# A change to a kernel

A Trainium2 kernel in raw Bass. Each change is traced through the code before it is run; then its result is given, and at the end why.

## The inputs

From the reference program:

~~~python
D_MODEL = 1024
BATCH = 1
SEQ = 512
DEPTH = 2
GRID_W = 64
CTX_LEN = 256
EPS = 1e-6
F_GROUPS = 4
F_GROUP_DIM = D_MODEL // 16
F_WIDTH = F_GROUPS * F_GROUP_DIM
M_HEADS = 4
M_HEAD_DIM = 3 * D_MODEL // 32
M_WIDTH = M_HEADS * M_HEAD_DIM
M_CHUNK = 64
K_CONV = 5
A_HEADS = 4
A_NOPE = 64
A_ROPE = 32
A_V = 3 * D_MODEL // 32
A_WIDTH = A_HEADS * A_V
Q_LORA = D_MODEL // 4
KV_LORA = D_MODEL // 8
Q_BLOCK = 128
ROPE_THETA = 10000.0
MLP_HIDDEN = 4 * D_MODEL
IN_WIDTHS = (F_WIDTH, M_WIDTH, M_WIDTH, M_WIDTH, M_WIDTH, 4 * M_HEADS, Q_LORA, KV_LORA, A_ROPE)
IN_WIDTH = F_WIDTH + 4 * M_WIDTH + 4 * M_HEADS + Q_LORA + KV_LORA + A_ROPE
MIX_WIDTH = F_WIDTH + M_WIDTH + A_WIDTH
HEAD_DIM = 64
A_Q_HEADS = 8
A_KV_HEADS = 2
B_GROUPS = ((128, 1), (512, 4), (2048, 16))
B_HEADS = 4
N_B = len(B_GROUPS)
D_FF = 4 * D_MODEL
A_Q_W = A_Q_HEADS * HEAD_DIM
A_KV_W = A_KV_HEADS * HEAD_DIM
B_W = B_HEADS * HEAD_DIM
IN_W = sum(IN_SIZES)
_drawn_inputs = setup_inputs
def setup_inputs(seed=0):
    out = dict(first_inputs(seed))
    for name, value in second_inputs(seed + 1).items():
        if name != "x":
            out[name + "_2"] = value
    return out
def setup_inputs(seed=0):
    import zlib
    import numpy as np
    out = dict(_drawn_inputs(seed))
    spreads = {}
    factors = {'g_norm1': 8.0,
     'g_norm2': 4.667,
     'g_mlstm': 8.0,
     'g_q_norm': 8.0,
     'g_kv_norm': 8.0,
     'g_final': 3.007,
     'g_mix_2': 4.308,
     'q_norm_a_2': 8.0,
     'k_norm_a_2': 8.0,
     'q_norm_b_2': 8.0,
     'k_norm_b_2': 8.0}
    for name, (base, spread) in spreads.items():
        noise = np.random.default_rng([zlib.crc32(name.encode()), seed]).standard_normal(out[name].shape)
        drawn = base * np.exp(spread * noise) if base else spread * noise
        out[name] = __import__('jax').numpy.asarray(drawn.astype(out[name].dtype))
    for name, factor in factors.items():
        out[name] = (out[name] * factor).astype(out[name].dtype)
    return out
~~~

## The kernel

This version passes the check below. Parts that the changes do not touch are left out, as marked.

~~~python
from contextlib import ExitStack, contextmanager
import concourse.bass as bass
from concourse import mybir
P = 128
D = 1024
KC = D // P
S = 512
C = 256
T_ALL = S + C
NT = S // P
NTC = T_ALL // P
EPS = 1e-6
MH, MD = 4, 96
NOPE, ROPE, AV = 64, 32, 96
FG = 64
HID = 4096
GRP = 512
# ... lines 18 to 20 left out
PCOLS = 128
NEG = -1e30
PB, PG1, PG2, PGQ, PGKV, PBI, PBF, PCONV, PGM = 0, 48, 56, 64, 66, 67, 68, 69, 109
PQA, PKA, PQB = 64, 65, 66
MODT = 24
MASK_COLS = 2 * 448 + 2 * P
# ... lines 27 to 33 stand in the diff
ACT = mybir.ActivationFunctionType
AX = mybir.AxisListType
# ... lines 36 to 45 left out
    def next(self, key, k=1):
        self.count[key] = self.count.get(key, 0) + k
        return self._value(key)
    def now(self, key, more=0):
        return self._value(key) + more
# ... lines 51 to 68 left out
def segments(n):
    return [(0, S)] if n == S else [(0, S), (S, n)]
def program(nc, io, per_pass):
    with ExitStack() as ctx:
        def sb(name, shape, dt=F32):
            return ctx.enter_context(nc.sbuf_tensor(name, shape, dt))
        def sem(name):
            return ctx.enter_context(nc.semaphore(name))
        x = sb("x", [P, KC, T_ALL])
        h_hi = sb("h_hi", [P, KC, T_ALL], F32R)
        h_lo = sb("h_lo", [P, KC, T_ALL], F32R)
# ... lines 80 to 86 left out
        ones = sb("ones", [P, P])
        prm = sb("prm", [P, PCOLS])
        cact = sb("cact", [P, 4, KC, 2])
        mod = sb("mod", [P, 48, 2])
        gain = sb("gain", [P, 2, KC, 2])
        gfin = sb("gfin", [P, KC])
        eps = sb("eps", [P, 1])
        small = sb("small", [P, 80])
        mxg = sb("mxg", [P, 32])
        shift = sb("shift", [P, KC, 4], F32R)
        pp = [ctx.enter_context(nc.psum_tensor(f"pair{i}", [P, PAIR_COLS], F32)) for i in range(4)]
# ... lines 98 to 115 left out
        tile_used = sem("tile_used")
        job_act = sem("job_for_act")
        job_dve = sem("job_for_dve")
        pair_free = [sem(f"pair_free{i}") for i in range(4)]
# ... lines 120 to 122 left out
        own_dve = sem("own_dve")
# ... lines 124 to 126 left out
        mod_used = sem("mod_used")
        act_dve = sem("act_dve")
        act_pool = sem("act_pool")
        act_pe = sem("act_pe")
        dve_act = sem("dve_act")
# ... lines 132 to 143 left out
        rope_done = sem("rope_done")
# ... lines 145 to 157 left out
        h_ready = sem("h_chunk_ready")
# ... lines 159 to 164 stand in the diff
        fold_done = sem("first_fold_done")
# ... lines 166 to 189 left out
        fold_ring = [area(4 * T_ALL + i * S, 2, 256) for i in range(MOD_RING)]
        n_sq = [area(i * T_ALL, T_ALL) for i in range(2)]
# ... lines 192 to 197 stand in the diff
        f_v = area(1536, NTC, 512)
# ... lines 199 to 259 left out
        g_sq = [area(GR0 + i * S, S) for i in range(2)]
        g_qg = [area(GR0 + (2 + i) * S, S) for i in range(2)]
# ... lines 262 to 283 left out
        mx_f = [area(2 * KC * S + i * S, S) for i in range(4)]
# ... lines 285 to 290 stand in the diff
        c_rd = [small[:, 44:50], small[:, 50:56]]
        c_ss = small[:, 56:62]
        c_rr = small[:, 62:68]
        def bank(b):
            return pp[b // 2][:, (b % 2) * S:(b % 2 + 1) * S]
# ... lines 296 to 318 left out
        def dil_mask(n):
            at, k = ((0, 448), (448, 448), (896, P), (896 + P, P))[n]
# ... lines 321 to 329 left out
        def up_pairs(layer):
# ... lines 331 to 336 stand in the diff
            if j < 6:
# ... lines 338 to 395 left out
        def _(pe):
# ... lines 397 to 407 left out
            def take_pair(p):
                pe.wait_ge(pair_free[p], t.next(pair_free[p]))
            def pair_read(p):
                pe.wait_ge(pair_free[p], t.now(pair_free[p], 1))
            def tile():
                slot = t.tile % 2
                t.tile += 1
                pe.wait_ge(w_lo_done, t.next("w_pe") + 2)
                return w_hi[slot], w_lo[slot]
# ... lines 417 to 429 left out
            def first_jobs(w, outs, n, signals):
                for k in range(KC):
                    h_wait(k)
                    for c, out in enumerate(outs):
# ... lines 434 to 437 left out
                        if k == KC - 1:
                            mm.then_inc(signals[c], 1)
            def shift_products(w, p, k):
                for c in range(2):
                    cols = slice(k * 256 + c * P, k * 256 + (c + 1) * P)
                    pe.matmul(pp[p][:, 4 * c:4 * c + 4], w[0][:, cols], shift[:, k, :], start=(k == c == 0), stop=False,
                              skip_group_check=True)
# ... lines 445 to 451 stand in the diff
                    for c, out in enumerate(outs):
                        for i, (a, r) in enumerate(((w[0], his), (w[0], los), (w[1], his))):
                            for m, (v, lo, hi, _) in enumerate(r):
                                first = k == 0 and i == 0
# ... lines 456 to 480 stand in the diff
                    mm = pe.matmul(out, a, b, start=first, stop=last)
# ... lines 482 to 484 left out
            def folded_products(tiles, i, s, sums, vectors):
                for c in range(2):
                    for v in range(vectors):
                        out = pp[3][:, bass.ds(i * (4 * tiles) + (S + s * 4 + c * 2 + v), 3 - vectors)]
                        mm = pe.matmul(out, sums[:, v, c * P:(c + 1) * P], ones[:, 0:3 - vectors], start=True, stop=True)
                return mm
# ... lines 491 to 523 left out
            def norm(n):
                barrier()
                pe.wait_ge(dve_pe, t.next(dve_pe))
                plain_job(0, [(pp[0][:, a:b], ones[:], n_acc[:, a:b], True, False) for a, b in segments(n)], None)
                pe.wait_ge(last_sq, t.next(last_sq))
                for a, b in segments(n):
                    mm = pe.matmul(pp[0][:, a:b], ones[:], n_sq[1][:, a:b], start=False, stop=True)
                mm.then_inc(job_act, 1)
            def norm_mod():
                take_pair(3)
                for ti in range(14, 18):
                    out = pp[2][0:2, ti % 4 * 256:(ti % 4 + 1) * 256] if ti < 16 else \
                        pp[3][0:2, (ti - 16) * 256:(ti - 15) * 256]
                    mod_row(ti, (2, 3, 4, 2)[ti - 14], out)
# ... lines 538 to 550 left out
            def first_down(w, n):
                def part(c, ks):
# ... lines 553 to 560 left out
                for c in range(2):
                    take_pair(c + 1)
# ... lines 563 to 576 stand in the diff
                        feature_job(w, KC, P, c * P, P, 256, H, n, p, tile_used if c else job_act,
                                    h_wait if first_group and c == 0 else None)
                for half in range(2):
                    w = tile()
                    if half == 0:
                        first_down(w, n)
# ... lines 583 to 602 stand in the diff
                    turn(3, rows_first, 8)
# ... lines 604 to 825 left out
            def bank_product(w, c0, width, slot, signal, k_wait=None):
# ... lines 827 to 834 left out
            def bank_rope(slot, sq, qg):
                pair_read(slot)
                take_pair(2)
# ... lines 838 to 846 stand in the diff
                    for k in ks:
                        for n, (a, b) in enumerate(passes(w, H)):
                            mm = pe.matmul(bank(1), a[:, k * 256 + P:(k + 1) * 256], b[:, k, 0:S],
# ... lines 850 to 882 left out
                def outputs(s):
# ... lines 884 to 887 left out
                    for kv in range(2):
                        mm = pe.matmul(bank(4 + 2 * (j % 2) + kv), g_va[kv][:, c, :], g_p[s % 3][:, kv, :],
                                       start=(c == 0), stop=(c == NT - 1))
# ... lines 891 to 901 stand in the diff
                t.next(rope_done)
                early, late = range(2), range(2, NT)
                maxima(0, early)
# ... lines 905 to 1071 left out
            def gates():
# ... lines 1073 to 1079 left out
                for _ in range(4):
                    w = tile()
                    for c in range(2):
# ... lines 1083 to 1089 left out
                        mm.then_inc(tile_used if c else job_dve, 1)
# ... lines 1091 to 1093 left out
                for i in range(1, 4):
                    w = tile()
                    for c in range(2):
# ... lines 1097 to 1115 stand in the diff
            barrier()
        @block.scalar
        def _(act):
# ... lines 1119 to 1126 left out
            def finish(ins, *signals):
                ins.then_inc(own_act, 1)
                act.wait_ge(own_act, t.next(own_act))
                for s in signals:
                    act.sem_inc(s, 1)
            def split():
                slot = t.tile % 2
                t.tile += 1
                act.wait_ge(raw_in[slot], t.next(raw_in[slot], 16))
                act.wait_ge(tile_used, t.next("split"))
                act.activation(w_hi[slot][:], raw[slot][:], ACT.Copy).then_inc(w_hi_done, 1)
            def job(last=False):
                if last:
                    act.wait_ge(tile_used, t.now("split", 1))
                else:
                    act.wait_ge(job_act, t.next(job_act))
# ... lines 1143 to 1180 left out
            def late_rows():
                act.wait_ge(mod_used, MOD_FIRST + 18)
                fourier_constants()
                act.wait_ge(rows_turned, 3)
                finish(act.activation(rows_first, pp[2][0:2, :], ACT.Copy), pair_free[2], rows_in)
                finish(act.activation(rows_last, pp[3][0:2, 0:S], ACT.Copy), pair_free[3], rows_in)
            def square(j, n):
                act.wait_ge(x_done, t.next(x_done))
                act.wait_ge(sq_free, t.next(sq_free))
                act.activation(n_sq[j % 2][:, 0:n], x[:, j, 0:n], ACT.Square).then_inc(act_dve if j < KC - 1 else last_sq, 1)
            def shift_high(which):
                act.activation(shift[:, :, 0:2], mod[:, 24 * which:24 * which + 8, :], ACT.Copy).then_inc(act_dve, 1)
            def raw_square(j, n, p):
                act.wait_ge(x_done, t.next(x_done))
                act.sem_inc(pair_free[p], 1)
                act.wait_ge(sq_free, t.next(sq_free))
                act.activation(n_sq[j % 2][:, 0:n], x[:, j, 0:n], ACT.Square).then_inc(act_pool if j < KC - 1 else last_sq, 1)
            def raw_high(j, n, which, spread):
# ... lines 1199 to 1224 stand in the diff
                    return
                finish(act.activation(n_r[:, 0:n], pp[0][:, 0:n], ACT.Ln, bias=eps[:, 0:1], scale=1.0 / D), pair_free[0])
                act.activation(n_r[:, 0:n], n_r[:, 0:n], ACT.Exp, scale=-0.5).then_inc(act_dve, 1)
                for j in range(KC):
                    act.wait_ge(dve_act, t.next(dve_act))
                    for s, (a, b) in enumerate(segments(n)):
                        ins = act.activation(h_hi[:, j, a:b], n_t[j % 4][:, a:b], ACT.Identity,
                                             bias=mod[:, 24 * which + j, s:s + 1])
                    ins.then_inc(act_dve, 1)
            def mlp(n, layer):
# ... lines 1235 to 1237 left out
                def group(i, last, first=False):
# ... lines 1239 to 1241 left out
                    for half in range(2):
# ... lines 1243 to 1252 left out
                        for c in range(2):
# ... lines 1254 to 1257 left out
                            act.activation(u_hi[:, 2 * half + c, 0:n], m_r[c][:, 0:n], ACT.Square).then_inc(hid_hi, 1)
                    for half in range(2):
                        split()
                        if half:
# ... lines 1262 to 1268 stand in the diff
                    act.dma_start(prm[:], io["prm"][layer + 1]).then_inc(const_in["prm"], 16)
                    for s in range(MOD_RING):
                        load_ring(0, s)
                group(0, False, True)
                with t.loop(HID // GRP - 2, f"mlp{layer}") as i:
                    group(i + 1, False)
# ... lines 1275 to 1283 stand in the diff
                    job()
                    act.activation(u_hi[:, c, 0:n], pp[c][:, 0:n], ACT.Copy).then_inc(act_dve, 1)
# ... lines 1286 to 1376 left out
                            act.wait_ge(tile_used, t.now("split", 2 if h + 1 < MH else 1))
# ... lines 1378 to 1474 left out
            def rope_scaled(slot, col, qg, sq):
                act.wait_ge(rope_done, t.next(rope_done))
                act.activation(qg, bank(slot), ACT.Copy, scale=prm[:, col:col + 1]).then_inc(act_pool, 1)
                act.activation(sq, bank(slot), ACT.Square).then_inc(pair_free[slot], 1)
# ... lines 1479 to 1487 stand in the diff
                def by_feature():
                    job(last=True)
                    act.activation(g_vt, bank(1), ACT.Copy).then_inc(pair_free[1], 1)
                def turned():
                    job()
# ... lines 1493 to 1501 stand in the diff
                rope_root(g_r[1])
                scaled(3, 1, True)
# ... lines 1504 to 1514 left out
                def sums(j):
# ... lines 1516 to 1647 left out
            act.dma_start(small[:, 0:64], io["cv"]).then_inc(const_in["start"], 16)
            act.dma_start(ident[:], io["ident"]).then_inc(const_in["start"], 16)
            act.dma_start(gfin[:], io["gfin"]).then_inc(const_in["start"], 16)
# ... lines 1651 to 1673 stand in the diff
        def _(dve):
# ... lines 1675 to 1679 left out
            dve.sem_inc(rope_done, 2)
# ... lines 1681 to 1689 left out
            def finish(ins, *signals):
                ins.then_inc(own_dve, 1)
                dve.wait_ge(own_dve, t.next(own_dve))
                for s in signals:
                    dve.sem_inc(s, 1)
            def split():
                slot = t.tile % 2
                t.tile += 1
                t.next("split")
                dve.wait_ge(w_hi_done, t.next(w_hi_done))
                dve.tensor_tensor(w_lo[slot][:], raw[slot][:], w_hi[slot][:].bitcast(F32), ALU.subtract)\
                   .then_inc(w_lo_done, 1)
            def job(last=False):
                if last:
                    dve.wait_ge(tile_used, t.now("split", 1))
                else:
                    dve.wait_ge(job_dve, t.next(job_dve))
            def heard(k=1):
                dve.wait_ge(act_dve, t.next(act_dve, k))
# ... lines 1709 to 1711 left out
            def raw_low(j, n, which, spread):
                heard()
                for (v, a, b, s), (h, _, _, _) in zip(raw_pieces(u6_lo, h_lo, j, n, spread),
# ... lines 1715 to 1731 stand in the diff
                                                   x[:, j, a:b], ALU.mult, ALU.add)
# ... lines 1733 to 1769 left out
            def first_mod():
# ... lines 1771 to 1793 left out
                dve.wait_ge(const_in["prm"], t.next("prm", 16))
                dve.wait_ge(rows_turned, 3)
                set_half(0, PG1)
            def set_half(which, col):
                at = 24 * which
                finish(dve.tensor_tensor(mod[:, at:at + 24, :],
                                         pp[3][:, S + 48 * which:S + 48 * which + 48].rearrange("p (a b) -> p a b", b=2),
# ... lines 1801 to 1823 stand in the diff
                        add_square(j, n)
                barrier()
                heard()
                if which is None:
                    for j in range(KC):
# ... lines 1829 to 1847 stand in the diff
                t.next(h_ready, KC)
# ... lines 1849 to 1854 stand in the diff
            def mlp(n, layer):
                def ring_fold(s):
                    if layer < 3:
                        dve.wait_ge(mod_used, t.next(mod_used) + MOD_FIRST - MOD_RING)
                        fold(layer + 1, s, mod_ring[s], fold_ring[s], 2 if layer == 0 else 1, mod_folded)
                def group(last, first=False):
                    for half in range(2):
                        if first and half == 0:
                            first_hidden(n, layer)
# ... lines 1864 to 1893 stand in the diff
                for i in range(n // P):
# ... lines 1895 to 2021 left out
            def mla(n):
# ... lines 2023 to 2026 left out
                R, X = slice(64, 96), slice(96, 128)
# ... lines 2028 to 2115 left out
                for i in range(2):
                    if i:
# ... lines 2118 to 2124 stand in the diff
                finish(dve.tensor_tensor(tm, bank(3), b_sin, ALU.mult), pair_free[3])
                dve.wait_ge(pool_dve, t.next(pool_dve))
                finish(dve.tensor_tensor(tm, tm, qc, ALU.add))
                heard()
# ... lines 2129 to 2135 stand in the diff
                def maxima(j, part=range(NT)):
                    for i in part:
# ... lines 2138 to 2144 stand in the diff
                rope(2)
                split()
                early, late = range(2), range(2, NT)
# ... lines 2148 to 2201 left out
                def scaled(pr):
                    heard()
                    finish(dve.reciprocal(d_sum, d_sum))
                    dve.tensor_tensor(d_y[pr][0:64], halves(bank(6)[0:64, :]), d_sum[0:64], ALU.mult)
                    finish(dve.tensor_tensor(d_y[pr][64:128], halves(bank(7)[64:128, :]), d_sum[64:128], ALU.mult),
                           dl_out_free, *([dve_act] if pr else []))
# ... lines 2208 to 2251 left out
            def gates():
# ... lines 2253 to 2256 left out
                for i in range(4):
                    split()
                    for c in range(2):
# ... lines 2260 to 2266 left out
                        dve.tensor_tensor(h_lo[:, j, 0:S], a, H32[:, j, 0:S], ALU.subtract).then_inc(h_ready, 1)
                for i in range(4):
# ... lines 2269 to 2294 stand in the diff
        def _(pool):
# ... lines 2296 to 2302 left out
            def norm(n):
                barrier()
            def add_squares(n):
# ... lines 2306 to 2351 left out
            def mla():
                barrier()
                R = slice(64, 96)
# ... lines 2355 to 2360 left out
            def rope_cos(part, qg, qc):
                for i in part:
                    pool.wait_ge(act_pool, t.next(act_pool))
                    pool.wait_ge(rope_done, t.next(rope_done))
                    pool.tensor_tensor(qc[i % 2], qg[i % 2], b_cos, ALU.mult).then_inc(pool_dve, 1)
# ... lines 2366 to 2381 stand in the diff
                rope_cos(range(5), g_qg, g_qc)
# ... lines 2383 to 2385 left out
                pool.memset(d_v[:, :, :, 64:128], 1.0)
# ... lines 2387 to 2392 stand in the diff
    k = w.shape[0] // rows
# ... lines 2394 to 2489 left out
    row, col = np.arange(S) // 64, np.arange(S) % 64
# ... lines 2491 to 2508 left out
        for half in range(2):
# ... lines 2510 to 2529 left out
    prm = np.zeros((4, P, PCOLS), f4)
# ... lines 2531 to 2534 left out
        first = l < 2
# ... lines 2536 to 2566 left out
    out.update(prm=prm, cv=np.ascontiguousarray(cv.transpose(1, 0, 2, 3).reshape(P, -1)), modw=modw, headw=headw)
# ... lines 2568 to 2586 left out
~~~

## The check

Each version is built for the chip and then run in the instruction-level simulator with its race detector on. The run must end, and the outputs must be finite and agree with the reference within bounds. A version can fail by a data race, a semaphore race, a deadlock, NaN or inf, wrong values, a read of memory that it has not written, or a refusal by the build. The simulator fills memory that was never written with NaN and refuses most reads of bytes that still belong to an earlier tile.

## Change 1, to the kernel above

~~~diff
--- before.py
+++ after.py
@@ -27,7 +27,7 @@
 MOD_FIRST, MOD_RING = 6, 3
 MOD_EARLY, MOD_NORM, MOD_FOLD = 14, 4, 6
 ARENA = 15360
-N_PHASES = 1 + 2 * 4 + 1 + 2 * 1 + 1
+N_PHASES = 1 + 4 + 3 + 1 + 1 + 1
 F32 = mybir.dt.float32
 F32R = mybir.dt.float32r
 ALU = mybir.AluOpType
@@ -159,6 +159,8 @@
         x_split = sem("raw_chunk_split")
         raw_used = sem("raw_chunk_used")
         acc_ready = sem("squares_added")
+        shift_done = sem("shift_products_done")
+        first_out = sem("first_tile_times_root")
         gates_in = sem("gates_in_sbuf")
         last_sq = sem("last_square")
         mod_folded = sem("mod_folded")
@@ -192,6 +194,9 @@
         n_acc = area(2 * T_ALL, T_ALL)
         n_r = area(3 * T_ALL, T_ALL)
         n_t = [area((4 + i) * T_ALL, T_ALL) for i in range(4)]
+        late_t = [area(15 * T_ALL + i * T_ALL, T_ALL) for i in range(4)]
+        late_r = area(19 * T_ALL, T_ALL)
+        late_y = [area(12 * T_ALL + i * S, S) for i in range(2)]
         m_r = [area((8 + i) * T_ALL, T_ALL) for i in range(2)]
         m_f = [area((10 + i) * T_ALL, T_ALL) for i in range(2)]
         f_pf = area(0, 2, T_ALL)
@@ -285,6 +290,7 @@
         g_mx = mxg[:].rearrange("p (a b) -> p a b", b=8)
         shift32 = shift[:].bitcast(F32)
         bias = small[:, 68:72].rearrange("p (a b) -> p a b", b=2)
+        scaled_bias = small[:, 72:74]
         cvec = small[:, 0:64].rearrange("p (a b c) -> p a b c", b=KC, c=2)
         c_den = small[:, 32:38]
         c_mx = small[:, 38:44]
@@ -331,6 +337,10 @@
             return ((0, 1), (2, 0)) if layer < 2 else ((2, 3), (1, 0))
         def sum_pairs(layer):
             return (2, 3) if layer < 2 else (1, 0)
+        def sum_places(layer, n):
+            return [(sum_pairs(layer)[0], a, a, b) for a, b in segments(n)]
+        def tail_places(n):
+            return [(3, 0, 0, S)] + ([(2, S, S, n)] if n > S else [])
         def raw_pieces(t6, th, j, n, spread):
             if not spread:
                 return [(th[:, j, a:b], a, b, s) for s, (a, b) in enumerate(segments(n))]
@@ -445,7 +455,8 @@
                     mm = pe.matmul(pp[p][:, 4 * c:4 * c + 2], w[1][:, cols], shift[:, k, 0:2], start=False,
                                    stop=(k == KC - 1), skip_group_check=True)
                 return mm
-            def raw_first_jobs(w, outs, n, spread, sum_pair, shift_pair, signals):
+            def raw_first_jobs(w, outs, n, spread, sums, shift_pair, signals):
+                sum_pair = sums[0][0]
                 for k in range(KC):
                     pe.wait_ge(x_split, t.next(x_split))
                     his, los = (raw_pieces(t6, th, k, n, spread) for t6, th in ((u6_hi, h_hi), (u6_lo, h_lo)))
@@ -456,25 +467,25 @@
                                 mm = pe.matmul(out[:, lo:hi], a[:, k * 256 + c * P:k * 256 + (c + 1) * P], v,
                                                start=first,
                                                stop=(k == KC - 1 and i == 2 and (not spread or m == len(r) - 1)))
-                        if k == KC - 1 and c == 0:
-                            mm.then_inc(signals[0], 1)
-                    mm.then_inc(raw_used, 1)
+                        if k == KC - 1:
+                            mm.then_inc(signals[c], 1)
+                    if k < KC - 1:
+                        mm.then_inc(raw_used, 1)
                     if k == 1:
                         pe.wait_ge(acc_ready, t.next(acc_ready))
                         take_pair(sum_pair)
-                        for a, b in segments(n):
-                            pe.matmul(pp[sum_pair][:, a:b], ones[:], n_acc[:, a:b], start=True, stop=False)
+                        take_pair(shift_pair)
+                        for p, at, a, b in sums:
+                            pe.matmul(pp[p][:, at:at + b - a], ones[:], n_acc[:, a:b], start=True, stop=False)
                         pe.wait_ge(last_sq, t.next(last_sq))
-                        for a, b in segments(n):
-                            mm = pe.matmul(pp[sum_pair][:, a:b], ones[:], n_sq[1][:, a:b], start=False, stop=True)
+                        for p, at, a, b in sums:
+                            mm = pe.matmul(pp[p][:, at:at + b - a], ones[:], n_sq[1][:, a:b], start=False, stop=True)
                         mm.then_inc(job_act, 1)
-                    if k == 2:
-                        take_pair(shift_pair)
-                        for before in range(2):
-                            shift_products(w, shift_pair, before)
-                    if k > 1:
-                        mm = shift_products(w, shift_pair, k)
-                mm.then_inc(signals[1], 1)
+                    if 2 <= k < 6:
+                        for part in (2 * k - 4, 2 * k - 3):
+                            mm = shift_products(w, shift_pair, part)
+                        if k == 5:
+                            mm.then_inc(shift_done, 1)
             def plain_job(p, parts, signal):
                 take_pair(p)
                 for out, a, b, first, last in parts:
@@ -563,14 +574,19 @@
                     part(c, range(3))
                 for c in range(2):
                     part(c, (3,)).then_inc(job_dve, 1)
-            def mlp_group(n, layer, i, first_group):
+            def mlp_group(n, layer, i, first_group, last=False):
+                def folds():
+                    for s in range(MOD_RING):
+                        pe.wait_ge(mod_folded, t.next(mod_folded) + MOD_RING)
+                        folded_products(MOD_RING, i, s, fold_ring[s], 2 if layer == 0 else 1).then_inc(mod_used, 1)
                 for half in range(2):
                     w = tile()
                     if first_group and half == 0:
                         a, b = up_pairs(layer)[0]
                         take_pair(a)
                         take_pair(b)
-                        raw_first_jobs(w, (pp[a], pp[b]), n, layer > 1, *sum_pairs(layer), (job_dve, tile_used))
+                        raw_first_jobs(w, (pp[a], pp[b]), n, layer > 1, sum_places(layer, n), sum_pairs(layer)[1],
+                                       (job_dve, tile_used))
                         continue
                     for c in range(2):
                         p = up_pairs(layer)[1][c] if first_group else (2 * half + c) % 3
@@ -583,20 +599,24 @@
                     for c in range(2 if half == 0 else 0, 4):
                         feature_job(w, 4, P, c * P, P, 512, U, n, (4 * half + c + 1) % 3,
                                     tile_used if c == 3 else job_dve)
-                if layer < 3:
-                    for s in range(MOD_RING):
-                        pe.wait_ge(mod_folded, t.next(mod_folded) + MOD_RING)
-                        folded_products(MOD_RING, i, s, fold_ring[s], 2 if layer == 0 else 1).then_inc(mod_used, 1)
+                        if last and layer < 3 and half and c == 0:
+                            folds()
+                if layer < 3 and not last:
+                    folds()
             def mlp(n, layer):
                 mlp_group(n, layer, 0, True)
                 with t.loop(HID // GRP - 2, f"mlp{layer}") as i:
                     mlp_group(n, layer, i + 1, False)
-                mlp_group(n, layer, HID // GRP - 1, False)
+                mlp_group(n, layer, HID // GRP - 1, False, True)
             def fourier(n):
                 w = tile()
                 take_pair(0)
                 take_pair(1)
-                first_jobs(w, (pp[0], pp[1]), n, (job_act, tile_used))
+                if n == S:
+                    raw_first_jobs(w, (pp[0], pp[1]), S, False, tail_places(T_ALL), 2, (job_dve, tile_used))
+                    t.next(h_ready, KC)
+                else:
+                    first_jobs(w, (pp[0], pp[1]), n, (job_act, tile_used))
                 pair_read(0)
                 pair_read(1)
                 if n > S:
@@ -838,9 +858,7 @@
                 pe.matmul(bank(2), b_blk, sq, start=True, stop=True).then_inc(job_act, 1)
                 take_pair(3)
                 pe.matmul(bank(3), b_perm, qg, start=True, stop=True).then_inc(job_dve, 1)
-            def gqa():
-                for p in range(4):
-                    pair_read(p)
+            def gqa(layer):
                 def by_feature(w, ks):
                     if 0 in ks:
                         take_pair(1)
@@ -891,11 +909,16 @@
                     mm.then_inc(st_used, 1)
                 take_pair(0)
                 take_pair(1)
-                first_jobs(tile(), (bank(0), bank(1)), S, (job_act, tile_used))
+                if layer == 3:
+                    raw_first_jobs(tile(), (bank(0), bank(1)), S, False, tail_places(S), 2, (job_dve, tile_used))
+                else:
+                    first_jobs(tile(), (bank(0), bank(1)), S, (job_act, tile_used))
+                for p in range(2, 4):
+                    pair_read(p)
                 pe.wait_ge(const_in["gqa"], t.next("gqa", 16))
                 bank_rope(0, g_sq[0], g_qg[0])
                 w = tile()
-                bank_product(w, 0, 256, 0, job_act)
+                bank_product(w, 0, 256, 0, job_act, h_wait if layer == 3 else None)
                 bank_rope(1, g_sq[1], g_qg[1])
                 bank_product(w, P, 256, 1, tile_used)
                 bank_rope(0, g_sq[0], g_qg[0])
@@ -1097,19 +1120,19 @@
                         feature_job(w, KC, P, c * P, P, 256, H, S, (2 * i + c + 2) % 4, tile_used if c else job_dve)
             barrier()
             first_mod()
+            norm(T_ALL)
+            norm_mod()
             for layer in range(2):
                 n = T_ALL if layer == 0 else S
-                norm(T_ALL)
-                if layer == 0:
-                    norm_mod()
                 fourier(n)
                 mlstm(n)
                 mla(n)
                 mlp(n, layer)
             norm(S)
             for layer in range(2, 4):
-                norm(S)
-                gqa()
+                if layer == 2:
+                    norm(S)
+                gqa(layer)
                 dilated()
                 gates()
                 mlp(S, layer)
@@ -1199,26 +1222,30 @@
                 for v, a, b, s in raw_pieces(u6_hi, h_hi, j, n, spread):
                     ins = act.activation(v, x[:, j, a:b], ACT.Copy, scale=gain[:, which, j, s:s + 1])
                 ins.then_inc(act_dve, 1)
-            def raw_norm(n, which, sum_pair):
+            def raw_norm(n, which, places, r, ring, first=None):
                 split()
                 job()
-                finish(act.activation(n_r[:, 0:n], pp[sum_pair][:, 0:n], ACT.Ln, bias=eps[:, 0:1], scale=1.0 / D),
-                       pair_free[sum_pair])
-                act.activation(n_r[:, 0:n], n_r[:, 0:n], ACT.Exp, scale=-0.5).then_inc(act_dve, 1)
+                for p, at, a, b in places:
+                    ins = act.activation(r[:, a:b], pp[p][:, at:at + b - a], ACT.Ln, bias=eps[:, 0:1], scale=1.0 / D)
+                finish(ins, pair_free[places[0][0]])
+                act.activation(r[:, 0:n], r[:, 0:n], ACT.Exp, scale=-0.5).then_inc(act_dve, 1)
                 for j in range(KC):
+                    if first and j == 5:
+                        first()
                     act.wait_ge(dve_act, t.next(dve_act))
-                    act.wait_ge(raw_used, t.next(raw_used))
+                    if j < KC - 1:
+                        act.wait_ge(raw_used, t.next(raw_used))
+                    else:
+                        act.wait_ge(tile_used, t.now("split", 1))
                     for s, (a, b) in enumerate(segments(n)):
-                        ins = act.activation(h_hi[:, j, a:b], n_t[j % 4][:, a:b], ACT.Identity,
+                        ins = act.activation(h_hi[:, j, a:b], ring[j % 4][:, a:b], ACT.Identity,
                                              bias=mod[:, 24 * which + j, s:s + 1])
                     ins.then_inc(act_dve, 1)
-            def norm(n, which=None, fresh=False, early=None):
+            def norm(n, which=None, fresh=False):
                 if fresh:
                     for j in range(KC):
                         square(j, n)
                 barrier()
-                if early:
-                    early()
                 job()
                 if which is None:
                     rsqrt_mean(n_r[:, 0:n], pp[0][:, 0:n], D, 0)
@@ -1262,7 +1289,15 @@
                             load(0)
                             load(1)
                             load(2)
-                        if last and layer < 3:
+                        if last and layer in (0, 2):
+                            if half == 0:
+                                shift_high(0)
+                            for c in range(4):
+                                raw_square(4 * half + c, n, (4 * half + c + 1) % 3)
+                                raw_high(4 * half + c, S, 0, False)
+                                if layer == 0 and half == c == 0:
+                                    fourier_constants()
+                        elif last and layer == 1:
                             for c in range(4):
                                 square(4 * half + c, n)
                 if layer < 3:
@@ -1275,9 +1310,15 @@
                 group(HID // GRP - 1, True)
             def fourier_constants():
                 act.dma_start(arena[:, 8 * T_ALL:8 * T_ALL + F_CONST], io["fconst"]).then_inc(const_in["fourier"], 16)
+            def first_features():
+                for c in range(2):
+                    act.wait_ge(first_out, t.next(first_out))
+                    act.activation(f_pf[:, c, 0:S], f_pf[:, c, 0:S], ACT.Identity, bias=bias[:, c, 0:1])\
+                       .then_inc(pair_free[c], 1)
             def fourier(n):
-                split()
-                for c in range(2):
+                if n > S:
+                    split()
+                for c in range(2 if n > S else 0):
                     job(last=c == 1)
                     act.activation(f_pf[:, c, 0:n], pp[c][:, 0:n], ACT.Copy).then_inc(pair_free[c], 1)
                 for c in range(2):
@@ -1479,9 +1520,21 @@
             def rope_root(out):
                 job()
                 rsqrt_mean(out, bank(2), 64, 2)
-            def gqa():
+            def gqa_tables():
                 act.dma_start(arena[:, 0:B0], io["brope"][0]).then_inc(const_in["gqa"], 16)
                 act.activation(g_sel, ident[:], ACT.Copy)
+            def first_rope():
+                gqa_tables()
+                for i in range(2):
+                    act.wait_ge(first_out, t.next(first_out))
+                    act.wait_ge(rope_done, t.next(rope_done))
+                    col = PKA if i == 0 else PQA
+                    act.activation(g_qg[i], late_y[i], ACT.Identity, bias=scaled_bias[:, i:i + 1],
+                                   scale=prm[:, col:col + 1]).then_inc(act_pool, 1)
+                    act.activation(g_sq[i], late_y[i], ACT.Square, bias=bias[:, i, 0:1]).then_inc(pair_free[i], 1)
+            def gqa(layer):
+                if layer == 2:
+                    gqa_tables()
                 def scaled(i, slot, last):
                     job(last=last)
                     rope_scaled(slot, PKA if i == 0 else PQA, g_qg[i % 2], g_sq[i % 2])
@@ -1493,9 +1546,10 @@
                     src = bank(1).rearrange("p (a b) -> p a b", b=P)
                     act.activation(g_va[0][:, :, 0:64], src[:, :, 0:64], ACT.Copy)
                     act.activation(g_va[1][:, :, 64:128], src[:, :, 64:128], ACT.Copy).then_inc(pair_free[1], 1)
-                split()
-                scaled(0, 0, False)
-                scaled(1, 1, True)
+                if layer == 2:
+                    split()
+                    scaled(0, 0, False)
+                    scaled(1, 1, True)
                 rope_root(g_r[0])
                 split()
                 scaled(2, 0, False)
@@ -1651,23 +1705,27 @@
             barrier()
             first_mod()
             split()
+            norm(T_ALL, 0)
+            late_rows()
             for layer in range(2):
                 n = T_ALL if layer == 0 else S
-                norm(T_ALL, 0, early=fourier_constants if layer else None)
-                if layer == 0:
-                    late_rows()
+                if layer:
+                    raw_norm(T_ALL, 0, tail_places(T_ALL), late_r, late_t, first_features)
                 fourier(n)
                 mlstm(n)
                 mla(n, layer)
-                raw_norm(n, 1, sum_pairs(layer)[0])
+                raw_norm(n, 1, sum_places(layer, n), n_r, n_t)
                 mlp(n, layer)
             norm(S)
             for layer in range(2, 4):
-                norm(S, 0, fresh=layer == 2)
-                gqa()
+                if layer == 2:
+                    norm(S, 0, fresh=True)
+                else:
+                    raw_norm(S, 0, tail_places(S), late_r, late_t, first_rope)
+                gqa(layer)
                 dilated()
                 gates()
-                raw_norm(S, 1, sum_pairs(layer)[0])
+                raw_norm(S, 1, sum_places(layer, S), n_r, n_t)
                 mlp(S, layer)
             barrier()
         @block.vector
@@ -1715,17 +1773,17 @@
                                                       raw_pieces(U632, H32, j, n, spread)):
                     ins = dve.scalar_tensor_tensor(v, x[:, j, a:b], gain[:, which, j, s:s + 1], h, ALU.mult, ALU.subtract)
                 ins.then_inc(x_split, 1)
-            def raw_residual(j, n, p, which, spread):
+            def raw_residual(j, n, p, gate_col, which, raw_n, spread):
                 for s, (a, b) in enumerate(segments(n)):
-                    ins = dve.scalar_tensor_tensor(x[:, j, a:b], pp[p][:, a:b], mod[:, 16 + j, s:s + 1], x[:, j, a:b],
+                    ins = dve.scalar_tensor_tensor(x[:, j, a:b], pp[p][:, a:b], mod[:, gate_col + j, s:s + 1], x[:, j, a:b],
                                                    ALU.mult, ALU.add)
                 ins.then_inc(x_done, 1)
                 if j == 0:
                     shift_low(which)
                 else:
-                    raw_low(j - 1, n, which, spread)
+                    raw_low(j - 1, raw_n, which, spread)
                 if j == KC - 1:
-                    raw_low(j, n, which, spread)
+                    raw_low(j, raw_n, which, spread)
             def residual(j, n, p, which, squares=False):
                 for s, (a, b) in enumerate(segments(n)):
                     ins = dve.scalar_tensor_tensor(x[:, j, a:b], pp[p][:, a:b], mod[:, 16 + 24 * which + j, s:s + 1],
@@ -1801,23 +1859,42 @@
                                          prm[:, PB + at:PB + at + 24].unsqueeze(2).to_broadcast([P, 24, 2]), ALU.add))
                 dve.scalar_tensor_tensor(gain[:, which], mod[:, at + 8:at + 16, :], 1.0,
                                          prm[:, col:col + 8].unsqueeze(2).to_broadcast([P, 8, 2]), ALU.add, ALU.mult)
-            def set_mod():
+            def folded_by(k):
+                dve.wait_ge(mod_used, t.now(mod_used) + k)
+            def second_half_mod():
+                folded_by(MOD_FIRST)
+                set_half(1, PG2)
+            def next_half_mod():
                 dve.wait_ge(const_in["prm"], t.next("prm", 16))
-                dve.wait_ge(mod_used, t.now(mod_used) + MOD_FIRST)
+                folded_by(MOD_FIRST)
                 set_half(0, PG1)
-                set_half(1, PG2)
-            def raw_norm(n, which):
+            def raw_norm(n, which, r, ring, first=None):
                 split()
                 heard()
-                chunks(n, which)
+                chunks(n, which, r, ring, first)
+            def shift_sum(p):
+                dve.wait_ge(shift_done, t.next(shift_done))
+                both = pp[p][:, 0:8].rearrange("p (c h s) -> p c s h", c=2, h=2)
+                finish(dve.tensor_reduce(bias, both, AX.X, ALU.add), pair_free[p])
             def first_hidden(n, layer):
                 (p, q), shift_pair = up_pairs(layer)[0], sum_pairs(layer)[1]
+                shift_sum(shift_pair)
                 job()
-                finish(dve.tensor_tensor(m_r[0][:, 0:n], pp[p][:, 0:n], n_r[:, 0:n], ALU.mult), pair_free[p])
+                finish(dve.tensor_tensor(m_r[0][:, 0:n], pp[p][:, 0:n], n_r[:, 0:n], ALU.mult), pair_free[p], dve_act)
                 job(last=True)
-                both = pp[shift_pair][:, 0:8].rearrange("p (c h s) -> p c s h", c=2, h=2)
-                finish(dve.tensor_reduce(bias, both, AX.X, ALU.add), pair_free[shift_pair], dve_act)
                 finish(dve.tensor_tensor(m_r[1][:, 0:n], pp[q][:, 0:n], n_r[:, 0:n], ALU.mult), pair_free[q], dve_act)
+            def first_features():
+                shift_sum(2)
+                for c in range(2):
+                    job(last=c == 1)
+                    dve.tensor_tensor(f_pf[:, c, 0:S], pp[c][:, 0:S], late_r[:, 0:S], ALU.mult).then_inc(first_out, 1)
+            def first_rope():
+                shift_sum(2)
+                for c, col in enumerate((PKA, PQA)):
+                    dve.tensor_tensor(scaled_bias[:, c:c + 1], bias[:, c, 0:1], prm[:, col:col + 1], ALU.mult)
+                for c in range(2):
+                    job(last=c == 1)
+                    dve.tensor_tensor(late_y[c], bank(c), late_r[:, 0:S], ALU.mult).then_inc(first_out, 1)
             def norm(n, which=None, fresh=False):
                 if fresh:
                     for j in range(KC):
@@ -1829,19 +1906,19 @@
                         finish(dve.scalar_tensor_tensor(x[:, j, 0:n], x[:, j, 0:n], gfin[:, j:j + 1], n_r[:, 0:n],
                                                         ALU.mult, ALU.mult), x_done)
                     return
-                chunks(n, which)
-            def chunks(n, which):
+                chunks(n, which, n_r, n_t, None)
+            def chunks(n, which, r, ring, first):
                 def scaled(j):
                     if j >= 4:
                         dve.wait_ge(h_ready, t.now(h_ready) - (KC - j + 3))
                     for s, (a, b) in enumerate(segments(n)):
-                        ins = dve.scalar_tensor_tensor(n_t[j % 4][:, a:b], x[:, j, a:b], gain[:, which, j, s:s + 1],
-                                                       n_r[:, a:b], ALU.mult, ALU.mult)
+                        ins = dve.scalar_tensor_tensor(ring[j % 4][:, a:b], x[:, j, a:b], gain[:, which, j, s:s + 1],
+                                                       r[:, a:b], ALU.mult, ALU.mult)
                     ins.then_inc(dve_act, 1)
                 def low(j):
                     heard()
                     for s, (a, b) in enumerate(segments(n)):
-                        ins = dve.scalar_tensor_tensor(h_lo[:, j, a:b], n_t[j % 4][:, a:b],
+                        ins = dve.scalar_tensor_tensor(h_lo[:, j, a:b], ring[j % 4][:, a:b],
                                                        mod[:, 24 * which + j, s:s + 1], H32[:, j, a:b],
                                                        ALU.add, ALU.subtract)
                     ins.then_inc(h_ready, 1)
@@ -1849,6 +1926,8 @@
                 scaled(0)
                 scaled(1)
                 for j in range(KC):
+                    if first and j == 5:
+                        first()
                     low(j)
                     if j + 2 < KC:
                         scaled(j + 2)
@@ -1864,30 +1943,38 @@
                         else:
                             split()
                         for c in range(2):
-                            if half and c == 0 and not first:
+                            if half and c == 0 and not first and not last:
                                 ring_fold(0)
                             dve.wait_ge(hid_hi, t.next(hid_hi))
                             dve.wait_ge(hid_full, t.next(hid_full) + 2)
                             dve.tensor_tensor(u_lo[:, 2 * half + c, 0:n], m_f[c][:, 0:n], U32[:, 2 * half + c, 0:n],
                                               ALU.subtract).then_inc(hid_lo, 1)
+                            if last and layer < 3 and 2 * half + c:
+                                if half == 0:
+                                    next_half_mod()
+                                ring_fold(2 * half + c - 1)
                     if first:
                         ring_fold(0)
                     for half in range(2):
                         split()
                         for c in range(4):
                             job(last=c == 3)
-                            residual(4 * half + c, n, (4 * half + c + 1) % 3, 1, last and layer < 3)
-                            if c == 1:
+                            j, p = 4 * half + c, (4 * half + c + 1) % 3
+                            if last and layer in (0, 2):
+                                raw_residual(j, n, p, 40, 0, S, False)
+                            else:
+                                residual(j, n, p, 1, last and layer < 3)
+                            if c == 1 and not last:
                                 ring_fold(1 + half)
                 group(False, True)
                 with t.loop(HID // GRP - 2, f"mlp{layer}"):
                     group(False)
                 group(True)
-                if layer < 3:
-                    set_mod()
+                if layer == 1:
+                    second_half_mod()
             def fourier(n):
-                split()
                 if n > S:
+                    split()
                     dve.wait_ge(rows_turned, 5)
                     dve.wait_ge(fold_used, MOD_FOLD)
                     set_half(1, PG2)
@@ -2118,7 +2205,7 @@
                         split()
                     for c in range(4):
                         job(last=c == 3)
-                        raw_residual(j, n, c, 1, False)
+                        raw_residual(j, n, c, 16, 1, n, False)
                         j += 1
             def bank_rope(tm, qc, root, hi, lo, source, back):
                 job()
@@ -2129,7 +2216,7 @@
                 finish(dve.tensor_tensor(tm, tm, root, ALU.mult))
                 finish(dve.tensor_copy(hi, source))
                 finish(dve.tensor_tensor(lo, source, back, ALU.subtract), rope_done)
-            def gqa():
+            def gqa(layer):
                 def rope(i):
                     hi, lo = (g_kh, g_kl) if i == 0 else (g_qh[:, i - 1, :], g_ql[:, i - 1, :])
                     bank_rope(g_tm, g_qc[i % 2], g_r[i % 2], hi, lo, g_tm, hi.bitcast(F32))
@@ -2138,7 +2225,8 @@
                         dve.wait_ge(max_scores, t.next(max_scores))
                         src = pp[2 + i % 2][:].rearrange("p (a b) -> p a b", b=S)
                         dve.tensor_reduce(g_mx[:, i, 2 * j:2 * j + 2], src, AX.X, ALU.max).then_inc(max_done, 1)
-                split()
+                if layer == 2:
+                    split()
                 rope(0)
                 split()
                 rope(1)
@@ -2269,26 +2357,33 @@
                     split()
                     for c in range(2):
                         job(last=c == 1)
-                        raw_residual(2 * i + c, S, (2 * i + c + 2) % 4, 1, True)
+                        raw_residual(2 * i + c, S, (2 * i + c + 2) % 4, 16, 1, S, True)
             dve.wait_ge(const_in["start"], 48)
             barrier()
             first_mod()
             split()
+            norm(T_ALL, 0)
             for layer in range(2):
                 n = T_ALL if layer == 0 else S
-                norm(T_ALL, 0)
+                if layer:
+                    raw_norm(T_ALL, 0, late_r, late_t, first_features)
+                    second_half_mod()
                 fourier(n)
                 mlstm(n)
                 mla(n)
-                raw_norm(n, 1)
+                raw_norm(n, 1, n_r, n_t)
                 mlp(n, layer)
             norm(S)
             for layer in range(2, 4):
-                norm(S, 0, fresh=layer == 2)
-                gqa()
+                if layer == 2:
+                    norm(S, 0, fresh=True)
+                else:
+                    raw_norm(S, 0, late_r, late_t, first_rope)
+                    second_half_mod()
+                gqa(layer)
                 dilated()
                 gates()
-                raw_norm(S, 1)
+                raw_norm(S, 1, n_r, n_t)
                 mlp(S, layer)
             barrier()
         @block.gpsimd
@@ -2366,16 +2461,19 @@
             pool.memset(ones[:], 1.0)
             pool.memset(eps[:], EPS)
             barrier()
+            norm(T_ALL)
             for layer in range(2):
                 n = T_ALL if layer == 0 else S
-                norm(T_ALL)
                 mlstm(n)
                 mla()
                 add_squares(n)
                 mlp(n, layer)
+                if layer == 0:
+                    add_squares(T_ALL)
             barrier()
             for layer in range(2, 4):
-                norm(S)
+                if layer == 2:
+                    norm(S)
                 pool.wait_ge(const_in["gqa"], t.next("gqa", 16))
                 pool.memset(g_va[0][:, :, 64:128], 1.0)
                 pool.memset(g_va[1][:, :, 0:64], 1.0)
@@ -2387,6 +2485,8 @@
                 rope_cos(range(2, 12), r_qg, r_qc)
                 add_squares(S)
                 mlp(S, layer)
+                if layer == 2:
+                    add_squares(S)
             barrier()
 def _w_tile(w, cols=None, rows=P):
     import numpy as np
~~~

### Trace

1. Hunks in order.
   - `N_PHASES` goes from 13 to 11. Semaphores `shift_done` and `first_out` are new.
   - `late_t`, `late_r`, `late_y` are new arena areas, and `scaled_bias = small[:, 72:74]` is new.
   - `sum_places` and `tail_places` place the sums.
   - PE `raw_first_jobs` gets new signals, both takes at k == 1, and shift products at k = 2..5.
   - PE `mlp_group` moves the last group's folds.
   - PE `fourier` and `gqa` use raw first products in layers 1 and 3.
   - ACT `raw_norm` takes places, ring and `first`. The last mlp group of layers 0 and 2 does raw squares and highs. `first_features`, `first_rope` and `gqa_tables` are new.
   - DVE `raw_residual` takes gate column and raw width. `set_mod` is split, and `shift_sum`, `first_features` and `first_rope` are added. The last group's `ring_fold` calls move.
   - Pool drops two norms and adds two `add_squares`.

2. Space and phases. `late_r` ends at 20 * 768 = 15360, exactly `ARENA`. `late_t` is 11520..14592 and `late_y` is 9216..10240. `small` has 80 columns, and 72:74 follows `bias` 68:72. Each engine loses `norm(T_ALL)` of layer 1 and `norm(S)` of layer 3, one barrier each: 13 - 2 = 11.

3. `raw_used`. PE increments at k = 0..6, seven times. ACT calls `t.next(raw_used)` for j = 0..6, and at j = 7 waits `tile_used, t.now("split", 1)`, which is `signals[1]` in every use. The counts agree.

4. Shift products. k = 2, 3, 4, 5 gives parts 0,1 / 2,3 / 4,5 / 6,7, so all eight chunks are covered, and start is true only at part 0, c 0. DVE writes the low shift in `raw_residual` j == 0, before the first `x_split`. `shift_done` rises once per call and `shift_sum` waits once. Could taking `shift_pair` at k == 1 block? In layer 0 it is pair 3, released by ACT's `raw_square(7)`. That depends on a product PE already issued, so no cycle forms.

5. PSUM of the tail sums, T_ALL. Pair 3 columns 0:512 are bank 6. Pair 2 columns 512:768 are bank 5, and the shift sums are bank 4. The modulation products sit at `pp[3][:, S + ...]`, bank 7. A `start=True` clears the bits of its own 2 KiB bank in the quadrants written, by the Trainium skill's page on PSUM, so bank 7 survives. Is pair 2 released while ACT still reads bank 5? ACT's two `Ln` instructions precede `Exp`, whose `act_dve` is heard before `chunks`, and `shift_sum(2)` runs at j == 5. ACT is done by then.

6. Pair counts in the last group. `raw_residual` releases no pair; `raw_square(j, n, (j + 1) % 3)` does, with the same p. At layer 1 entry pairs 0, 1, 2 were released by j = 5, 6, 7, and pair 3 by the mlp `shift_sum`.

7. Modulation by halves. Column = 12 i + 4 s + 2 c + v, so half 0 (48 columns) comes from groups 0..3. `next_half_mod` runs with 21 ring folds counted, waiting `mod_used` at 21 + 6 beyond earlier layers: groups 0..6 are complete. `set_half(0)` then reads bank 7. The last group's PE `folds()` wait for `mod_folded`, incremented only after that read. It overwrites `mod[:, 0:24]`, while this mlp's gate is column 40.

8. Does ACT's `shift_high(0)` read `mod` before it is set? It has no wait of its own. DVE does `next_half_mod` at index 1, then `split()` for the second up tile. PE's second up products wait `w_lo_done` from that split, and ACT's half 1 work waits for those products before the down half. The write is therefore ordered. `ring_fold(0..2)` at indices 1, 2, 3 need `mod_used` only from group 6. PE's `folds()` in the second down tile need those folds, already issued. This chain does not close on itself.

9. `act_dve` order. ACT gives one for `shift_high`, then one per `raw_high`. DVE hears one in `shift_low` at j = 0, then `raw_low(0..6)` at j = 1..7 and `raw_low(7)`: nine each. Pool's seven squares come through `act_pool`, the eighth through `last_sq`.

10. The interleaved `first` callbacks. DVE through j = 4 has done `low(4)` and `scaled(6)`. At j = 5 it waits `shift_done`, `job_dve`, `tile_used`. PE needs eight `x_split`, `acc_ready` and `last_sq`, all produced before `raw_norm`. ACT waits `first_out` at j == 5 after giving high(4). DVE writes two `first_out`, ACT consumes two and releases pairs 0 and 1. No engine waits on a later one.

11. Arena without the barrier. `f_pf` at 0..1536 overwrites `n_sq`. Pool's reads precede `acc_ready` and PE's `n_sq[1]` read precedes `job_act`, which precedes `Exp` and `heard()`. The Fourier DMA lands at 6144 on over `m_r`/`m_f`; it follows `x_done` of j = 0, after all four `u_lo` writes. `brope` goes to 0:B0 at ACT j == 5, after the sums. The sizes `F_CONST` and B0 and the place of `g_va` against 11520..15360 are left out.

12. `first_rope` arithmetic. `g_qg` = col * y + col * bias, and the square takes y + bias. In layer 3 `pair_free` 0 and 1 match `rope_scaled`'s releases, and `rope_done` is consumed twice. Moving `pair_read` 2 and 3 after the first tile is harmless, since banks 0 and 1 lie in pp[0], guarded by `take_pair(0)`.

13. `second_half_mod` after `raw_norm`. It reads bank 7 after pair 3 was released by ACT's `Ln`. Could PE overwrite bank 7 sooner? In layer 3 PE's full use of pp[3] in `maxima` needs DVE's `rope`, issued later. In layer 1 PE passes `pair_read(0)` and `pair_read(1)` at j == 5, before DVE reaches the read. The products that follow are left out, so which columns of pair 3 they touch cannot be told. This stays the weakest point.

14. `h_ready`. PE in layer 1 only counts `t.next(h_ready, KC)`, and Fourier's first tile reads the raw h. In layer 3 `bank_product(..., h_wait)` consumes the eight.

15. Weighing. No printed line gives a fault. The riskiest accesses are ACT's unguarded read of `mod`, closed by DVE's `split()` after `next_half_mod`, and the bank 7 read in layer 1, left open by missing lines. The forecast is a pass; a data race there is the main alternative.

Verdict before the run: it passes the check (chance of passing: 70 in 100).

### Result

The version failed with a data race.

~~~text
RaceCondition: Single-core race (core 0)
READ(mod) without proper synchronization with prior op WRITE(mod) which is DVE instruction #1047, but this READ is only synchronized with DVE instructions through #1044.
Prior Instruction I-18178 : DVE TensorTensor wait:S[mod_used]>=45 out=[dt.float32@mod_set:[[96, 128], [1, 48]]] in=[dt.float32@pair3_set+512:[[1024, 128], [1, 48]], dt.float32@prm_set:[[128, 128], [1, 24], [0, 2]]] op=AluOpType.add  update:S[own_dve]++1
Current Instruction I-14031 : ACT Activation out=[dt.float32r@shift_set:[[32, 128], [4, 8], [1, 2]]] in=[dt.float32@mod_set:[[96, 128], [1, 16]], 0, 1, 0] func=ActivationFunctionType.Copy  update:S[act_dve]++1
~~~

## Trying a fix

The READ is ACT's `shift_high(0)`, copying `mod[:, 0:8, :]`; the WRITE, DVE #1047, is `set_half(0, PG1)` from `next_half_mod`. Its wait, 45, is MOD_FIRST 6 + 18 + 21 ring folds: layer 0's last group. ACT is ordered only through #1044. `job(last=True)` waits `t.now("split", 1)`, so splits run one tile ahead. DVE's split after `next_half_mod` therefore prepares the first down tile, and the second up tile was split before the write. ACT can finish both up tiles and reach the added `shift_high(0)` without that write. The repair must put the copy after a DVE signal issued behind the write. `raw_square(0)` already waits for `x_done`, and `shift_low` needs the copy only after that signal. The same line serves layer 2.

~~~diff
--- before.py
+++ after.py
@@ -1291,8 +1291,8 @@
                             load(2)
                         if last and layer in (0, 2):
-                            if half == 0:
-                                shift_high(0)
                             for c in range(4):
                                 raw_square(4 * half + c, n, (4 * half + c + 1) % 3)
+                                if half == c == 0:
+                                    shift_high(0)
                                 raw_high(4 * half + c, S, 0, False)
                                 if layer == 0 and half == c == 0:
~~~

`finish` completes the `mod` write before DVE reaches the residual that raises `x_done`, so the copy follows it. `act_dve` still rises for the shift before `raw_high(0)`, and all counts stay. The first square needs `sq_free`, which likely depends only on earlier squares, so no cycle should form. The remaining risk is a second fault that this race hid, such as the bank 7 read or an arena overlap in left-out lines. Chance of passing: 66 in 100.

The patched version passed the check.

The pass confirms that ordering the copy behind `x_done` removes the reported race, and that no deadlock or count fault follows in the simulator; the patched version was not run on a chip. It cures the fault, giving up only the overlap of this copy with the wait for the first residual. That ACT can finish both up tiles before the write rests partly on left-out lines of its mlp group.

## Why change 1 failed

A read by one engine of what another wrote needs a semaphore increment that comes after the write has completed, and a wait that links the read to it, directly or through other engines. On a chip ACT could read the old modulation and give wrong values: the Trainium skill's architecture page says engines meet only through semaphores. Before the change, `norm` and its barrier followed `set_mod`, so ACT read the new half of `mod` only after that barrier.

The trace in hindsight. Step 8 went wrong. It asked the right question, then claimed that "PE's second up products wait `w_lo_done` from that split" and closed with "The write is therefore ordered". It assumed that a split serves the tile of its own half. The printed `split()` before the layer loops, and `job(last=True)` waiting on `t.now("split", 1)`, point to a split one tile ahead. Listing ACT's printed waits before `shift_high(0)` against that offset would have shown none reaching the write. Step 15 repeated the closure, and its "No printed line gives a fault" fell with it: the unguarded `shift_high(0)` is printed.

Step 9 counted `act_dve` correctly, but that semaphore orders DVE after ACT, not ACT after the write. Step 13's bank 7 doubt is not what the message reports. The patched version keeps those lines, and its pass supports their order in the simulator only.

To carry over. When a change moves a producer and a consumer of a shared buffer out from behind a barrier, name the exact increment after the write that the reader waits for, directly or through other engines. Where weight splits run a tile ahead, work out which tile each split feeds before using it as that link.
